# A change to a kernel

A Trainium2 kernel in raw Bass. Each change is traced through the code before it is run; then its result is given, and at the end why.

## The inputs

From the reference program:

~~~python
D_MODEL = 1024
BATCH = 1
SEQ = 1024
DEPTH = 2
DEC_BATCH = 8
DEC_SEQ = 8
PAST_LEN = 8192
PAGE_SIZE = 128
N_EVEN = (DEPTH + 1) // 2
N_ODD = DEPTH // 2
HG_HEADS = 4
HG_KDIM = 128
HG_VDIM = D_MODEL // 2 // HG_HEADS
HG_QDIM = HG_HEADS * HG_KDIM
HG_WIDTH = HG_HEADS * HG_VDIM
MLA_HEADS = 4
QK_NOPE = 128
QK_ROPE = 64
V_HEAD = 128
Q_LORA = 384
KV_LORA = 256
LAT_DIM = KV_LORA + QK_ROPE
MLA_WIDTH = MLA_HEADS * V_HEAD
MLA_SCALE = (QK_NOPE + QK_ROPE) ** -0.5
ROPE_THETA = 10000.0
Q_BLOCK = 128
NEG_BIG = -1e30
TINY = 1e-30
GLA_HEADS = 4
GLA_KEY = D_MODEL // 2
GLA_VAL = D_MODEL
GLA_HK = GLA_KEY // GLA_HEADS
GLA_HV = GLA_VAL // GLA_HEADS
GATE_RANK = 16
GATE_TAU = 16.0
D_FF = 4 * D_MODEL
CHUNK = 64
EPS = 1e-6
EVEN_SPLIT = [HG_QDIM, HG_QDIM, HG_WIDTH, HG_WIDTH, Q_LORA, KV_LORA, QK_ROPE]
EVEN_COLS = sum(EVEN_SPLIT)
ODD_SPLIT = [GLA_KEY, GLA_KEY, GLA_VAL, GLA_VAL, GATE_RANK]
ODD_COLS = sum(ODD_SPLIT)
kernel_name = 'hybrid_hgrn2_mla_gla_decode_step'
~~~

The reference program's inputs, by name, type and shape:

~~~text
x_prompt: float32 [1, 1024, 1024]
x_sample: float32 [8, 8, 1024]
cache_mla: float32 [1, 640, 128, 320]
state_hgrn: float32 [1, 8, 4, 128, 128]
state_gla: float32 [1, 8, 4, 128, 256]
page_table: int32 [8, 64]
norm_mix: float32 [2, 1024]
norm_mlp: float32 [2, 1024]
norm_final: float32 [1024]
w_in_even: float32 [1, 1024, 2752]
lower_bounds: float32 [1, 512]
hgrn_norm: float32 [1, 128]
q_norm: float32 [1, 384]
w_uq: float32 [1, 384, 768]
kv_norm: float32 [1, 256]
w_uk: float32 [1, 4, 256, 128]
w_uv: float32 [1, 4, 256, 128]
w_out_even: float32 [1, 1024, 1024]
w_in_odd: float32 [1, 1024, 3088]
w_alpha2: float32 [1, 16, 512]
b_alpha: float32 [1, 512]
gla_norm: float32 [1, 256]
w_out_odd: float32 [1, 1024, 1024]
w_up: float32 [2, 1024, 4096]
w_down: float32 [2, 4096, 1024]
~~~

## The kernel

This version passes the check below. Parts that the changes do not touch are left out, as marked.

~~~python
import math
from contextlib import ExitStack
import numpy as np
import concourse.bass as bass
from concourse import mybir
F32 = mybir.dt.float32
F32R = mybir.dt.float32r
I32 = mybir.dt.int32
ACT = mybir.ActivationFunctionType
ALU = mybir.AluOpType
AX = mybir.AxisListType
P = 128
D = 1024
KD = D // P
SEQ = 1024
NB, TS = 8, 8
NS = NB * TS
T = SEQ + NS
HEADS = 4
# ... lines 20 to 33 left out
LEVELS = [1, 2, 4, 8, 16, 32, 64]
# ... lines 35 to 60 left out
    def sem(self, name):
        self.sems.append(self.nc.alloc_semaphore(f"{self.name}_{name}"))
        return self.sems[-1]
# ... lines 64 to 67 left out
    def block(self):
        return self.stack.enter_context(self.nc.Block())
# ... lines 70 to 101 stand in the diff
    return pe.matmul(out, w_lo, x_hi, start=False, stop=last, skip_group_check=onto)
def keep_running(pe, K, bank, count):
# ... lines 104 to 108 left out
def load_stage(nc, K, following, second):
    with Stage(nc, "load", K.used) as s:
# ... lines 111 to 117 left out
        def _(sp):
            load_following(sp, K, following, K.first_in)
            fetch(sp, 1)
            sp.dma_start(K.acc[:, 0:KD * P].rearrange("p (k n) -> p k n", n=P), second).then_inc(K.second_in, 16)
# ... lines 122 to 134 left out
def store_stage(nc, K):
    with Stage(nc, "store", K.used) as s:
# ... lines 137 to 141 left out
        turned, squared, rooted, inverted, normed = (s.sem(n) for n in ("turned", "squared", "rooted", "inverted", "normed"))
# ... lines 143 to 149 left out
        def _(pe):
            for tile in range(TILES):
                if tile >= 4:
                    pe.wait_ge(normed, tile - 3)
# ... lines 154 to 169 left out
        def _(dve):
            dve.wait_ge(weight_in, 16)
            for tile in range(TILES):
# ... lines 173 to 178 left out
                dve.scalar_tensor_tensor(out=y[0:n, tile % 4, :], in0=tp[tile % 4][0:n], scalar=rstd[0:n, tile:tile + 1],
                                         in1=weight[0:n, :], op0=ALU.mult, op1=ALU.mult).then_inc(normed, 1)
        @block.sync
        def _(sp):
            sp.dma_start(weight[:], K.norm_final.rearrange("(a d) -> a d", a=1).broadcast_to([P, D])).then_inc(weight_in, 16)
            for tile in range(TILES):
                sp.wait_ge(normed, tile + 1)
# ... lines 186 to 246 left out
class FirstWeights:
# ... lines 248 to 250 left out
    def half(self, i):
        return [v[:, i * 512:(i + 1) * 512] for v in self.views]
# ... lines 253 to 281 left out
    for step in range(KD + LAG):
# ... lines 283 to 301 left out
def mlp_stage(nc, K, name, norm, w_up, w_down, following):
    PAIRS, HALF = FF // (2 * P), T // 2
    C = HALF // 2
# ... lines 305 to 317 left out
    STEPS = STEPS_UP + len(DOWN)
# ... lines 319 to 325 left out
    with Stage(nc, name, K.used) as s:
# ... lines 327 to 335 left out
        X = [s.ps(f"X{i}", [P, 2, 512]) for i in range(2)]
        Y, Z = s.ps("Y", [P, 2, 512]), s.ps("Z", [P, 2, 512])
# ... lines 338 to 424 left out
        FIRST_FORMS = {1: (0, 0), 2: (1, 0), 3: (1, 1), B12: (0, 1)}
# ... lines 426 to 493 left out
        def _(act):
# ... lines 495 to 518 left out
            def x_high(p):
                n = place[p]
                for kt in range(4):
                    if p in FIRST_FORMS:
                        odd, half = FIRST_FORMS[p]
                        k = 2 * kt + odd
                        act.activation(f_hi[:, n, kt, :], x_part(k, half), ACT.Copy, scale=w_norm(k)).then_inc(xhi_done, 1)
# ... lines 526 to 686 left out
        def _(dve):
# ... lines 688 to 691 left out
            def x_low(p):
                n = place[p]
                for kt in range(4):
                    dve.wait_ge(xhi_done, 4 * HIGHS.index(p) + kt + 1)
                    if p in FIRST_FORMS:
                        odd, half = FIRST_FORMS[p]
# ... lines 698 to 703 left out
            def plain_out(m, n):
                part = PARTS[n]
                bank, b, half = {"11": (X[0], b11, 0), "21": (Y, b21, 0), "12": (Z, b12, 1), "22": (X[1], b22, 1)}[part]
# ... lines 707 to 723 left out
            def c_relu(m, p):
                b, half, n = {2: (b11, 0, 0), 7: (b22, 1, 1), 3: (b12, 1, 2)}[p]
# ... lines 726 to 756 left out
            def down_add(v, p):
                i = step_down[v, p]
                g = v % GROUPS
                bank, k, half = {1: (X[v % 2], 0, 0), 2: (Y, 0, 0), 6: (X[v % 2], 0, 1), 5: (Z, 1, 1), 7: (X[v % 2], 1, 1),
# ... lines 761 to 944 left out
def even_stage(nc, K, M):
# ... lines 946 to 956 left out
    with Stage(nc, "even", K.used) as s:
# ... lines 958 to 960 left out
        bank = [[s.ps(f"bank{i}{c}", [P, 512]) for c in range(NC)] for i in range(2)]
# ... lines 962 to 978 left out
        first = FirstWeights(s, K.first, *(v[:, 0].rearrange("p k n -> p (k n)") for v in (w_hi, w_lo)), hi_done, lo_done)
        s.take_over([K.const_in, K.first_in, K.second_in, *K.x_in])
        second = K.acc[:, 0:KD * P].rearrange("p (k n) -> p k n", n=P)
# ... lines 982 to 1016 left out
        def _(act):
            def split(g):
                i = g % 2
                act.activation(w_hi[:, i, :, :], second if g == 1 else raw[i], ACT.Copy).then_inc(hi_done, 1)
# ... lines 1021 to 1072 left out
        def _(dve):
            first.low(dve, 0)
            for k in range(KD):
# ... lines 1076 to 1079 left out
                if k == 3:
                    dve.wait_ge(hi_done, 2)
                    dve.tensor_tensor(w_lo[:, 1, :, :], second, r32(w_hi[:, 1, :, :]), ALU.subtract).then_inc(lo_done, 1)
# ... lines 1083 to 1168 left out
def latent_stage(nc, K, M):
# ... lines 1170 to 1189 left out
    with Stage(nc, "latent", K.used) as s:
# ... lines 1191 to 1207 left out
        def wait_filled(eng, name):
            eng.wait_ge(filled, at[name] + 1)
        def wait_read(eng, name):
            eng.wait_ge(read_dve if USES[at[name]][1] == "D" else read_act, read_at[name])
        def pairs(ap):
# ... lines 1213 to 1222 left out
        def _(pool):
            s.clear_used()
            for k in range(3):
                pool.wait_ge(whi_done, 2 * k + 2)
                pool.tensor_tensor(w_lo[:, k, 0:4, :], M.w_uq[:, k, :, 0:P], r32(w_hi[:, k, 0:4, :]), ALU.subtract)
                pool.tensor_tensor(pairs(w_lo[:, k:k + 1, 4:6, :]), M.w_uq[:, k:k + 1, :, P:192],
                                   pairs(r32(w_hi[:, k:k + 1, 4:6, :])), ALU.subtract).then_inc(wlo_done, 1)
        @block.tensor
        def _(pe):
# ... lines 1232 to 1241 left out
            def queries(g):
# ... lines 1243 to 1307 left out
        def _(act):
            def copy(o, x):
                return act.activation(o, x, ACT.Copy)
            for k in range(3):
                copy(w_hi[:, k, 0:4, :], M.w_uq[:, k, :, 0:P]).then_inc(whi_done, 1)
                copy(pairs(w_hi[:, k:k + 1, 4:6, :]), M.w_uq[:, k:k + 1, :, P:192]).then_inc(whi_done, 1)
# ... lines 1314 to 1406 left out
    if step in M.TWICE:
        ask(M.COME - 1, M.kd_more, M.kd_more_in)
def prompt_attention_stage(nc, K, M):
# ... lines 1410 to 1417 left out
    with Stage(nc, "pattn", K.used) as s:
# ... lines 1419 to 1423 left out
        S = [s.ps(f"S{i}", [P, SEQ]) for i in range(2)]
# ... lines 1425 to 1431 left out
        M.levels = K.first[:].bitcast(I32).rearrange("p (l t) -> p l t", l=len(LEVELS) + 1)
# ... lines 1433 to 1441 left out
        def _(sp):
            sp.dma_start(pages[:], K.page_table.broadcast_to([P, NB * PAGES])).then_inc(table_in, 16)
# ... lines 1444 to 1450 left out
            sp.dma_start(M.levels, K.c_levels).then_inc(ends, 16)
# ... lines 1452 to 1598 left out
def even_mix_stage(nc, K, M, following):
    Q = HEADS * TS
    GR, BL = 4, 4
    STEPS = NB * PAGES // (GR * BL)
# ... lines 1603 to 1608 left out
        return 5 if step in M.TWICE else 8
# ... lines 1610 to 1615 left out
    C = SEQ // P
    L, LS, UC = len(LEVELS) + 1, 4, 4
    SLOTS = 2 * STEPS // HEADS
    LEAD = 4
# ... lines 1620 to 1622 left out
    def banks_in_order():
        uses = [(("k", 0, u), "D" if u in DVE_UNITS else "A") for u in range(units(0))]
        def of_slot(slot):
            for h in range(HEADS):
                own = slot + LEAD - SLOTS * h
# ... lines 1628 to 1639 left out
        for step in range(STEPS):
# ... lines 1641 to 1655 left out
    def sigmoids_at(step):
        return any(2 * step + LEAD - SLOTS * h == 14 for h in range(HEADS))
    with Stage(nc, "mix", K.used) as s:
        lat = s.sb("lat", [P, RING - M.AHEAD, ROWF])
        keys = s.sb("keys", [P, 3 * 5 * 256])
# ... lines 1661 to 1668 left out
        hq, logf, hk, hb, soft, q_dec = (K.xT[:, i, :] for i in (M.HQ, M.LOGF, M.HK, M.HB, 4, 5))
        x = [K.xT[:, 6, :], K.xT[:, 7, :]]
        gate_sig, ho = x
        dec = s.sb("dec", [P, 2, T])
        sq, rstd = dec[:, 0, :], dec[:, 1, :]
# ... lines 1674 to 1679 stand in the diff
        levels, starts, own = M.levels, K.acc, s.sb("own", [NS, NB])
        M.kd_more, M.kd_more_in = s.sb("kd_more", [P, 4, LAT]), s.sem("kd_more_in")
        last_dec = s.sb("last_dec", [P, C + NB])
# ... lines 1683 to 1688 stand in the diff
        mask_in, table_in = s.sem("mask_in"), s.sem("table_in")
        kd_in = M.kd_in
# ... lines 1691 to 1705 left out
            "q_silu", "q_ready", "logged", "clamped", "b_made", "k_diff", "expb_out", "k_decay"))
        q_dec_made, k_dec_made, diffed, decayed, x_made, paired, a_out = (s.sem(n) for n in (
# ... lines 1708 to 1714 stand in the diff
            return slice(base + h * P, base + (h + 1) * P)
        def half(ap, m, second):
            n = ap.shape[-1]
            return ap.rearrange("p (n m) -> p n m", m=2 * m)[:, :, m:2 * m] if second else \
                ap.rearrange("p (n m) -> p n m", m=2 * m)[:, :, 0:m]
        def width(n):
            return T if n + 1 < LS else SEQ
# ... lines 1722 to 1743 left out
        def _(sp):
# ... lines 1745 to 1750 left out
            def store_o(h):
                sp.wait_ge(final, h + 1)
# ... lines 1753 to 1763 left out
            def output_gate(h):
                if h:
                    sp.wait_ge(final, h)
                sp.dma_start(gate[:], K.z[row(Z_G, h), :]).then_inc(gate_in, 16)
            def next_query(h):
                sp.wait_ge(x_made, 7 * h + 7)
                sp.wait_ge(paired, L * h + 1)
# ... lines 1771 to 1801 left out
            for n in range(-LEAD, 0):
# ... lines 1803 to 1808 left out
            sp.wait_ge(a_out, L * HEADS)
            load_following(sp, K, following, following_in)
            sp.wait_ge(x_made, 7 * HEADS)
            sp.wait_ge(paired, L * HEADS)
# ... lines 1813 to 1817 left out
            for h, free in enumerate((None, None, (h_valued, 2 * HEADS), (gate_made, HEADS))):
# ... lines 1819 to 1827 left out
        def _(pool):
# ... lines 1829 to 1840 left out
            def difference(h, n):
# ... lines 1842 to 1845 left out
                if n == 1 and h:
                    pool.wait_ge(normed, h)
                if n >= 2:
                    pool.wait_ge(x_made, 7 * h + n - 1)
                w, d = width(n), LEVELS[n]
                blocks = hb[:, 0:w].rearrange("p (n m) -> p n m", m=2 * d)
                pool.tensor_tensor(dec[:, n % 2, 0:w].rearrange("p (n m) -> p n m", m=2 * d), blocks,
                                   blocks[:, :, d - 1:d].broadcast_to([P, w // (2 * d), 2 * d]),
                                   ALU.subtract).then_inc(diffed, 1)
            def own_values(h):
                pool.wait_ge(*emptied(("v", h, 2)))
                if h:
# ... lines 1858 to 1863 stand in the diff
            def slot(n):
                for h in range(HEADS):
                    own_slot = n + LEAD - SLOTS * h
                    if own_slot == -1 and h:
                        prepare_q(h)
                    if 4 <= own_slot <= 10:
                        difference(h, own_slot - 4)
# ... lines 1871 to 1876 stand in the diff
                pool.wait_ge(M.o_stored[i], 16 * HEADS // 2)
            pool.memset(a[:], 0.0).then_inc(cleared, 1)
            pool.wait_ge(h_const, 16)
            fetch(2)
            for n in range(-2 - LEAD, 0):
# ... lines 1882 to 1889 left out
        def _(pe):
# ... lines 1891 to 1906 left out
            def score(step):
# ... lines 1908 to 1915 left out
                def part(odd, c, j, rows):
                    out = S[j * Q:(j + 1) * Q, odd, 0:256]
                    first, last = rows is not None, rows is None and c == (1 if not odd else LAST_FULL[j in turned_groups(M, step)])
                    rows = rows or slice(0, P)
# ... lines 1920 to 1927 left out
                    return pe.matmul(out, q[rows, f, b, :], keys[rows, col:col + 256], start=first, stop=last)
                for j in range(GR):
                    part(0, 2, j, slice(0, ROPE))
                for j in range(GR):
                    part(1, 2 if j in turned_groups(M, step) else 0, j, slice(ROPE, P))
# ... lines 1933 to 1945 left out
            def value(step):
# ... lines 1947 to 1951 left out
                for h in range(HEADS):
                    if 2 * (step + 1) == SLOTS * h + 16 - LEAD:
                        pe.wait_ge(h_o_out, h + 1)
                    if h and 2 * (step + 1) == SLOTS * h + 4 - LEAD:
                        pe.wait_ge(a_out, L * h + 1)
                for r in range(BL):
                    for j in range(GR):
                        row = r * (KV_LORA if j in turned_groups(M, step) else LAT)
                        end = pe.matmul(O[j * Q:(j + 1) * Q, 0:KV_LORA], pT[:, place[r], j * Q:(j + 1) * Q],
                                        latents(step, j)[:, row:row + KV_LORA], start=(r == 0), stop=(r == BL - 1))
# ... lines 1962 to 1970 left out
            def level(h, li):
                if li == 0:
                    if h:
                        pe.wait_ge(k_ready, h)
                        pe.wait_ge(q_ready, h)
                        pe.wait_ge(h_o_out, h)
# ... lines 1977 to 1991 stand in the diff
                b = bank(("U", h, n))
                pe.wait_ge(*emptied(("v", h, 2)))
                pe.wait_ge(*emptied(("d", h, 2)))
                for c in range(UC):
                    end = pe.matmul(b[:, c * P:(c + 1) * P], k_tok[:, n * UC + c, :], v_tok[:, n * UC + c, :],
                                    start=True, stop=True)
# ... lines 1998 to 2003 stand in the diff
                    end = pe.matmul(HB[:, c, :], v_tok[:, c, :], a[:, c, :], start=True, stop=(c == 0))
                    if c:
                        end = pe.matmul(HB[:, c, :], state[:, c - 1, :], q_dec[:, c * P:(c + 1) * P], start=False, stop=True)
                end.then_inc(h_valued, 1)
                pe.wait_ge(s0_in, 16 * h + 16)
                pe.wait_ge(gathered, (SLOTS * h + 14 - LEAD) // 2)
                pe.matmul(o_sample, v_tok[0:NS, C, :], a[0:NS, C, 0:NS], start=True, stop=False)
                for bi in range(NB):
                    t = slice(bi * TS, (bi + 1) * TS)
                    end = pe.matmul(o_sample[:, t], s0[:, bi, :], q_dec[:, SEQ + bi * TS:SEQ + (bi + 1) * TS], start=False,
                                    stop=(bi == NB - 1))
                end.then_inc(h_valued, 1)
# ... lines 2016 to 2027 left out
            def slot(n):
                for h in range(HEADS):
                    own_slot = n + LEAD - SLOTS * h
                    if own_slot == first_level_at(h):
                        level(h, 0)
                    if 7 <= own_slot <= 13:
                        level(h, own_slot - 6)
# ... lines 2035 to 2058 left out
            for step in range(STEPS):
                later = step + 1 < STEPS
# ... lines 2061 to 2064 left out
                if later:
# ... lines 2066 to 2076 left out
        def _(act):
            def copy_keys(step, u):
# ... lines 2079 to 2082 left out
                act.activation(keys[:, u * 512:u * 512 + w], bank_of(("k", step, u))[:, 0:w], ACT.Copy).then_inc(read_act, 1)
# ... lines 2084 to 2100 left out
            def sigmoids(h):
                if h:
                    act.wait_ge(f_in, 16 * h)
                if h:
                    act.wait_ge(x_made, 7 * h)
                    act.wait_ge(k_dec_made, h)
                    act.wait_ge(paired, L * (h - 1) + 1)
# ... lines 2108 to 2114 left out
            def gate_sigmoid(h):
                act.wait_ge(gate_in, 16 * h + 16)
                act.wait_ge(paired, L * h + L)
# ... lines 2118 to 2121 left out
            def decay_forms(h):
                if h:
                    act.wait_ge(b_made, h)
                    act.wait_ge(h_valued, 2 * h)
# ... lines 2126 to 2129 left out
            def decays(h, n):
# ... lines 2131 to 2133 left out
                act.activation(half(d, LEVELS[n], True), half(d, LEVELS[n], True), ACT.Exp).then_inc(decayed, 1)
# ... lines 2135 to 2143 left out
            def copy_values(h):
                if h:
                    act.wait_ge(h_valued, 2 * h)
# ... lines 2147 to 2152 left out
            def head_out(h):
                act.wait_ge(a_out, L * h + L)
                act.wait_ge(h_valued, 2 * h + 1)
                act.activation(ho[:, 0:SEQ], HB[:].rearrange("p c t -> p (c t)"), ACT.Copy)
                act.activation(sq[:, 0:SEQ], HB[:].rearrange("p c t -> p (c t)"), ACT.Square)
                act.wait_ge(h_valued, 2 * h + 2)
# ... lines 2159 to 2165 left out
            def root(h):
                act.wait_ge(*emptied(("m", h, NC - 1)))
                act.activation(rstd, rstd, ACT.Exp, scale=-0.5).then_inc(rstd_out, 1)
# ... lines 2169 to 2217 left out
            for step in range(STEPS):
                later = step + 1 < STEPS
# ... lines 2220 to 2225 left out
                early = 4 if sigmoids_at(step) else 2
# ... lines 2227 to 2236 left out
        def _(dve):
            def copy_keys(step, u):
# ... lines 2239 to 2242 left out
                dve.tensor_copy(keys[:, u * 512:u * 512 + w], bank_of(("k", step, u))[:, 0:w]).then_inc(read_dve, 1)
# ... lines 2244 to 2254 left out
            def gather(step):
                col, before = slice(step, step + 1), slice(step - 1, step)
# ... lines 2257 to 2281 left out
            def to_chunk_end(h):
# ... lines 2283 to 2285 left out
                for t0, t1, w in ((0, SEQ, P), (SEQ, T, TS)):
                    bl = hb[:, t0:t1].rearrange("p (n m) -> p n m", m=w)
                    end = dve.tensor_tensor(soft[:, t0:t1].rearrange("p (n m) -> p n m", m=w),
                                            bl[:, :, w - 1:w].broadcast_to([P, (t1 - t0) // w, w]), bl, ALU.subtract)
                end.then_inc(k_diff, 1)
            def decayed_queries(h):
# ... lines 2292 to 2295 left out
                dve.tensor_copy(last_dec[:, C:C + NB], q_dec[:, SEQ + TS - 1:T:TS]).then_inc(last_made, 1)
                dve.wait_ge(last_made, h + 1)
# ... lines 2298 to 2303 left out
            def scale(h, n):
                d, w, z = LEVELS[n], width(n), n % 2
                dve.wait_ge(decayed, 7 * h + n + 1)
                if n == 0 and h:
                    dve.wait_ge(gate_made, h)
                if n == 1 and h:
                    dve.wait_ge(ho_stored, 16 * h)
                if n >= 2:
                    dve.wait_ge(paired, L * h + n)
                dve.tensor_tensor(half(x[z][:, 0:w], d, False), half(dec[:, z, 0:w], d, False),
                                  half(hk[:, 0:w], d, False), ALU.mult)
                dve.tensor_tensor(half(x[z][:, 0:w], d, True), half(dec[:, z, 0:w], d, True),
                                  half(hq[:, 0:w], d, True), ALU.mult).then_inc(x_made, 1)
            def keep(h, li):
                dve.wait_ge(paired, L * h + li + 1)
# ... lines 2319 to 2335 stand in the diff
                if li == 0:
                    dve.copy_predicated(a[0:NS, C, 0:NS], levels[0:NS, 0, 0:NS], pair[0]).then_inc(a_out, 1)
                    return
                d = LEVELS[li - 1]
                dve.copy_predicated(half(a[0:NS, C, 0:NS], d, True), half(levels[0:NS, li, 0:NS], d, True),
                                    half(pair[li % 2], d, True)).then_inc(a_out, 1)
            def states(h, n):
                dve.wait_ge(*filled(("U", h, n)))
                b = bank_of(("U", h, n))
                if n == 0 and h:
                    dve.wait_ge(state_stored, 16 * h)
                    dve.wait_ge(h_valued, 2 * h)
# ... lines 2348 to 2356 left out
            def sample_states(h):
                dve.wait_ge(h_valued, 2 * h + 2)
# ... lines 2359 to 2367 left out
            def normalise(h):
                dve.wait_ge(rstd_out, h + 1)
                dve.wait_ge(h_o_out, h + 1)
                dve.scalar_tensor_tensor(out=ho, in0=ho, scalar=w_norm[:, 0:1], in1=rstd, op0=ALU.mult, op1=ALU.mult
                                         ).then_inc(normed, 1)
            def apply_gate(h):
                dve.wait_ge(gate_made, h + 1)
                dve.wait_ge(normed, h + 1)
                dve.tensor_tensor(ho, ho, gate[:], ALU.mult).then_inc(final, 1)
            def slot(n):
                for h in range(HEADS):
                    own_slot = n + LEAD - SLOTS * h
# ... lines 2380 to 2391 left out
                for h in range(HEADS):
                    if n + LEAD - SLOTS * h == 19:
                        apply_gate(h)
            def keep_slot(n):
                for h in range(HEADS):
                    own_slot = n + LEAD - SLOTS * h
# ... lines 2398 to 2449 left out
            for step in range(STEPS):
                later = step + 1 < STEPS
# ... lines 2452 to 2466 left out
def odd_stage(nc, K, G, following):
# ... lines 2468 to 2480 left out
    LS = 4
# ... lines 2482 to 2500 left out
    with Stage(nc, "odd", K.used) as s:
# ... lines 2502 to 2504 left out
        bank = [[s.ps(f"bank{i}{c}", [P, 512]) for c in range(NC)] for i in range(2)]
# ... lines 2506 to 2524 left out
        diffed, decayed, form_made, last_made, scan_in = (s.sem(n) for n in (
# ... lines 2526 to 2528 left out
        first = FirstWeights(s, K.first, *(v[:, 0].rearrange("p k n -> p (k n)") for v in (w_hi, w_lo)), hi_done, lo_done)
        block = s.block()
        wv = K.w_in_odd[0].rearrange("(k p) n -> p k n", p=P)
        def half(ap, m, second):
            return ap.rearrange("p (n m) -> p n m", m=2 * m)[:, :, m:2 * m] if second else \
                ap.rearrange("p (n m) -> p n m", m=2 * m)[:, :, 0:m]
# ... lines 2535 to 2543 left out
        def _(sp):
# ... lines 2545 to 2558 left out
            def load_scan():
# ... lines 2560 to 2568 left out
                sp.dma_start(G.levels, K.c_levels).then_inc(scan_in, 16)
# ... lines 2570 to 2596 left out
        def _(act):
# ... lines 2598 to 2611 left out
            def decay(h, n):
# ... lines 2613 to 2622 left out
                act.activation(half(d, LEVELS[n], True), half(d, LEVELS[n], True), ACT.Exp).then_inc(decayed, 1)
# ... lines 2624 to 2652 left out
        def _(dve):
# ... lines 2654 to 2694 left out
            def scale(h, n):
# ... lines 2696 to 2702 left out
                if n == Q_DEC:
                    C = SEQ // P
                    dve.tensor_copy(last_dec[:, h, 0:C], d[:, P - 1:SEQ:P])
                    dve.tensor_copy(last_dec[:, h, C:C + NB], d[:, SEQ + TS - 1:T:TS]).then_inc(last_made, 1)
                    dve.wait_ge(last_made, h + 1)
# ... lines 2708 to 2711 left out
                dve.tensor_tensor(half(d, m, True), half(d, m, True), half(q[:, 0:w], m, True), ALU.mult).then_inc(form_made, 1)
# ... lines 2713 to 2720 left out
        def _(pool):
            s.clear_used()
            def split(g):
                i = g % 2
                if g == GATE:
                    pool.wait_ge(raw_in[i], 16 * (g // 2 + i))
                    pool.tensor_tensor(w_gate[:, :, 0:GATE_RANK], raw[i][:, :, 0:GATE_RANK],
                                       K.norms[:, 2, :].unsqueeze(2).broadcast_to([P, KD, GATE_RANK]), ALU.mult).then_inc(lo_done, 1)
# ... lines 2729 to 2802 left out
def gla_stage(nc, K, G):
    VC = 2
    V = VC * P
    C = SEQ // P
    L, LS = len(LEVELS) + 1, 4
    ITEMS, FB, RB = L + 1, G.FB, 5
    QW = 32
    K_DEC, Q_DEC = len(LEVELS), len(LEVELS) + 1
    UC = 512 // V
    SLOTS = L
# ... lines 2813 to 2824 left out
    def banks_in_order():
        uses = []
        for p in range(HEADS + 1):
            for i in range(SLOTS):
# ... lines 2829 to 2832 left out
                if p and i == sample_slot(p):
                    uses.append((("os", p - 1, 0), "A"))
# ... lines 2835 to 2851 left out
    with Stage(nc, "gla", K.used) as s:
        f = G.f
        v, early_gate = s.sb("v", [P, VC, T]), s.sb("gate", [P, VC, T])
        k_dec, q_dec = s.sb("k_dec", [P, T]), s.sb("q_dec", [P, T + QW - TS])
        o_turned = s.sb("o_turned", [P, 2, V])
# ... lines 2857 to 2867 stand in the diff
        norm_in, cleared, own4_made = s.sem("norm_in"), s.sem("cleared"), s.sem("own4_made")
        k_in, v_in, q_in, gate_in, s0_in = (s.sem(n) for n in ("k_in", "v_in", "q_in", "gate_in", "s0_in"))
# ... lines 2870 to 2876 stand in the diff
        block = s.block()
        def half(ap, m, second):
            return ap.rearrange("p (n m) -> p n m", m=2 * m)[:, :, m:2 * m] if second else \
                ap.rearrange("p (n m) -> p n m", m=2 * m)[:, :, 0:m]
# ... lines 2881 to 2888 left out
        def wait_filled(eng, name):
            eng.wait_ge(filled, at[name] + 1)
# ... lines 2891 to 2898 left out
        def rows(base, h, width=P):
            return slice(base + h * width, base + (h + 1) * width)
        @block.sync
        def _(sp):
            def load_item(h, i):
                n = ITEMS * h + i
                before_h, before = divmod(n - FB, ITEMS)
                sp.wait_ge(paired, L * before_h + max(before - 1, 0) + 1)
                if i < 2:
                    dst, src = item(h, i), K.z[rows((G_K, G_Q)[i], h), :]
                else:
                    w = T if i - 1 < LS else SEQ
# ... lines 2911 to 2919 left out
            def load_queries(h):
                if h:
                    sp.wait_ge(filled, at["os", h - 1, 0] + 1)
                sp.dma_start(q_dec[:, 0:T], K.forms[h, Q_DEC, :, :]).then_inc(q_in, 16)
            def load_gate(h):
                if h + 1 == HEADS:
                    sp.wait_ge(paired, L * HEADS)
                elif h:
                    sp.wait_ge(final, VC * h)
# ... lines 2929 to 2943 left out
            for p in range(HEADS + 1):
                for i in range(SLOTS):
# ... lines 2946 to 2959 left out
        def _(pool):
# ... lines 2961 to 2967 left out
            def own_values(h):
# ... lines 2969 to 2972 left out
                else:
                    for sem, value in zip(G.z_out, G.z_stored):
# ... lines 2975 to 2980 stand in the diff
                sq = sq_of(h)
                pool.tensor_tensor(sq[:, 0, :], sq[:, 0, :], sq[:, 1, :], ALU.add).then_inc(o_summed, 1)
# ... lines 2983 to 2987 left out
                pool.dma_start(K.gla_sample[:, h, :, :].rearrange("b k v -> k b v"), s0[:, h % 2, :, :]).then_inc(s0_stored[h % 2], 16)
            for p in range(HEADS + 1):
# ... lines 2990 to 2995 stand in the diff
                        store_s0(p - 1)
                    if i == 7 and p < HEADS:
# ... lines 2998 to 3003 left out
        def _(pe):
# ... lines 3005 to 3008 left out
            def level(h, li):
                if li == 0:
                    wait_item(pe, h, 0)
                    wait_item(pe, h, 1)
                    first, second = item(h, 0), item(h, 1)
# ... lines 3014 to 3023 stand in the diff
                pe.wait_ge(k_in, 16 * h + 16)
# ... lines 3025 to 3050 left out
            def values(h, part):
# ... lines 3052 to 3057 stand in the diff
                    out, of = b[:, n * P:(n + 1) * P], slice(vc * P, (vc + 1) * P)
# ... lines 3059 to 3074 left out
            def sample_values(h):
                b = bank(("os", h, 0))
                pe.wait_ge(a_out, L * h + L)
                wait_read(pe, ("oq", h, 0))
                own_rows = K.ident[:].rearrange("p (j n) -> p j n", n=QW)[:, :, 0:TS]
                for vc in range(VC):
                    out, of = b[:, vc * NS:(vc + 1) * NS], slice(vc * P, (vc + 1) * P)
# ... lines 3082 to 3098 left out
            for p in range(HEADS + 1):
                for i in range(SLOTS):
                    if p and i == sample_slot(p):
                        sample_queries(p - 1)
                    if p < HEADS:
                        level(p, i)
# ... lines 3105 to 3120 left out
        def _(act):
            def value_out(h, part):
# ... lines 3123 to 3127 left out
                if part == 0 and 2 <= h < HEADS - 1:
                    act.wait_ge(final, VC * (h - 1))
                act.activation(o_of(h)[:, vc, t], b[:], ACT.Copy).then_inc(o_read, 1)
                act.activation(sq_of(h)[:, vc, t], b[:], ACT.Square).then_inc(read_act, 1)
            def sample_out(h):
                b = bank_of(("os", h, 0))[:, 0:VC * NS].rearrange("p (c t) -> p c t", c=VC)
                wait_filled(act, ("os", h, 0))
                if h == HEADS - 1:
                    act.wait_ge(paired, L * HEADS)
                act.activation(o_of(h)[:, :, SEQ:T], b, ACT.Copy)
                act.activation(sq_of(h)[:, :, SEQ:T], b, ACT.Square).then_inc(read_act, 1)
                wait_read(act, ("os", h, 0))
# ... lines 3140 to 3151 left out
            def copy_values(h):
                if h:
                    wait_filled(act, ("os", h - 1, 0))
# ... lines 3155 to 3163 left out
            def gate_silu(h):
                act.wait_ge(*((last_gate_in, 16) if h + 1 == HEADS else (gate_in, 16 * h + 16)))
                act.activation(gate_of(h)[:], gate_of(h)[:], ACT.Silu).then_inc(gate_made, 1)
            def roots(h):
                if h:
                    act.wait_ge(normed, VC * h)
# ... lines 3170 to 3174 left out
                act.activation(rstd[:], rstd[:], ACT.Exp, scale=-0.5).then_inc(rstd_out, 1)
            def queries_out(h):
                wait_filled(act, ("oq", h, 0))
                if h:
                    wait_filled(act, ("os", h - 1, 0))
                act.activation(o_turned[:].rearrange("p m v -> p (m v)"), bank_of(("oq", h, 0))[:], ACT.Copy).then_inc(read_act, 1)
            for p in range(HEADS + 1):
                for i in range(SLOTS):
# ... lines 3183 to 3194 left out
                    if 0 < p < HEADS and i == 7:
                        roots(p - 1)
        @block.vector
        def _(dve):
            def keep(h, li):
                dve.wait_ge(paired, L * h + li + 1)
                a_h = a[:, h % 2, :, :]
                if li == 0:
                    if h >= 2:
# ... lines 3204 to 3215 stand in the diff
                end.then_inc(a_out, 1)
            def states(h, groups):
# ... lines 3218 to 3234 left out
            def sample_states(h):
                wait_filled(dve, ("os", h, 0))
# ... lines 3237 to 3247 left out
            def normalise(h):
                dve.wait_ge(rstd_out, h + 1)
                dve.wait_ge(o_read, 5 * h + 5)
                dve.wait_ge(norm_in, 16)
                for c in range(VC):
                    dve.scalar_tensor_tensor(out=o_of(h)[:, c, :], in0=o_of(h)[:, c, :], scalar=w_norm[:, c:c + 1],
                                             in1=rstd[:], op0=ALU.mult, op1=ALU.mult).then_inc(normed, 1)
            def apply_gate(h):
                dve.wait_ge(gate_made, h + 1)
                for c in range(VC):
                    dve.wait_ge(normed, VC * h + c + 1)
                    dve.tensor_tensor(K.xT[:, VC * h + c, :], o_of(h)[:, c, :], gate_of(h)[:, c, :], ALU.mult).then_inc(final, 1)
            def sum_last_squares():
                sq = G.last_sq
                wait_read(dve, ("o", HEADS - 1, 2))
                for t in (slice(0, 512), slice(SEQ, T)):
                    dve.tensor_tensor(sq[:, 0, t], sq[:, 0, t], sq[:, 1, t], ALU.add)
            for p in range(HEADS + 1):
                for i in range(SLOTS):
# ... lines 3267 to 3277 left out
def even_out_stage(nc, K, M, following):
# ... lines 3279 to 3284 left out
    with Stage(nc, "evenout", K.used) as s:
# ... lines 3286 to 3294 left out
        bank = [[s.ps(f"bank{i}{c}", [P, 512]) for c in range(NC)] for i in range(2)]
# ... lines 3296 to 3304 left out
        first = FirstWeights(s, K.first, *(v[:, 0].rearrange("p k n -> p (k n)") for v in (w_hi, w_lo)), hi_done, lo_done)
# ... lines 3306 to 3377 left out
        def _(dve):
# ... lines 3379 to 3388 left out
            dve.tensor_tensor(part[:].rearrange("b (j q) -> b j q", q=Q), maxima,
                              top[:].unsqueeze(1).broadcast_to([NB, GR + 1, Q]), ALU.subtract).then_inc(merged, 1)
# ... lines 3391 to 3399 left out
            dve.tensor_tensor(weight[:].rearrange("b (j q) -> b j q", q=Q), weight[:].rearrange("b (j q) -> b j q", q=Q),
                              total[:, 1:2, :].broadcast_to([NB, GR + 1, Q]), ALU.mult).then_inc(weighed, 1)
# ... lines 3402 to 3407 left out
            dve.tensor_tensor(sel[:], M.fold[:].unsqueeze(1).broadcast_to([P, NB, Q]),
                              share[:].unsqueeze(2).broadcast_to([P, NB, Q]), ALU.mult).then_inc(shared, 1)
# ... lines 3410 to 3432 left out
        def _(pe):
# ... lines 3434 to 3439 left out
            def early(g, k):
# ... lines 3441 to 3508 left out
def odd_out_stage(nc, K, G, following):
    N, VC, LAST = KD, 2, 6
    V = VC * P
    with Stage(nc, "oddout", K.used) as s:
# ... lines 3513 to 3515 left out
        bank = [[s.ps(f"bank{i}{c}", [P, 512]) for c in range(NC)] for i in range(2)]
# ... lines 3517 to 3522 left out
        o_summed, mean_made, logged, rstd_out, normed, final = (s.sem(n) for n in (
            "o_summed", "mean_made", "logged", "rstd_out", "normed", "final"))
        first = FirstWeights(s, K.first, *(v[:, 0].rearrange("p k n -> p (k n)") for v in (w_hi, w_lo)), hi_done, lo_done)
# ... lines 3526 to 3557 left out
        def _(act):
            def high(k):
                if k >= LAST:
                    act.wait_ge(final, k - LAST + 1)
# ... lines 3562 to 3581 left out
            act.activation(G.rstd[:], G.rstd[:], ACT.Exp, scale=-0.5).then_inc(rstd_out, 1)
# ... lines 3583 to 3590 left out
        def _(dve):
# ... lines 3592 to 3594 left out
            def normalise(c):
                dve.scalar_tensor_tensor(out=o[:, c, :], in0=o[:, c, :], scalar=G.w_norm[:, c:c + 1],
                                         in1=G.rstd[:], op0=ALU.mult, op1=ALU.mult).then_inc(normed, 1)
            def gate(c):
                dve.wait_ge(normed, c + 1)
                dve.tensor_tensor(K.xT[:, LAST + c, :], o[:, c, :], G.last_gate[:, c, :], ALU.mult).then_inc(final, 1)
# ... lines 3601 to 3608 left out
            dve.wait_ge(rstd_out, 1)
# ... lines 3610 to 3674 left out
        M.HQ, M.LOGF, M.HK, M.HB, M.SIG = 0, 1, 2, 3, 6
# ... lines 3676 to 3694 left out
def second_mixer(nc, K, between, following):
    with ExitStack() as stack:
# ... lines 3697 to 3702 left out
        L = len(LEVELS) + 1
        G.levels = G.starts[:, 0:L * P].bitcast(I32).rearrange("p (l t) -> p l t", l=L)
# ... lines 3705 to 3717 left out
        K.first, K.acc = keep("first", [P, KD * P]), keep("acc", [P, T])
# ... lines 3719 to 3730 left out
def constants():
# ... lines 3732 to 3741 left out
    causal = np.where(t <= s, 0, NEG).astype(f)
    tok, row = np.arange(NS), np.arange(HEADS * TS)
# ... lines 3744 to 3749 stand in the diff
    return dict(c_ident=np.eye(P, dtype=f), c_cos=cos, c_sin=sin, c_rot=rot, c_causal=causal,
                c_newmask=np.where(seen, 0, NEG).astype(f), c_levels=np.stack(pairs, 1).astype(np.int32),
# ... lines 3752 to 3768 left out
def bind(nc, a, o):
# ... lines 3770 to 3785 left out
    K.forms = nc.dram_tensor("forms", [HEADS, len(LEVELS) + 2, P, T], F32, kind="Internal").ap()
# ... lines 3787 to 3808 left out
~~~

## The check

Each version is built for the chip and then run in the instruction-level simulator with its race detector on. The run must end, and the outputs must be finite and agree with the reference within bounds. A version can fail by a data race, a semaphore race, a deadlock, NaN or inf, wrong values, a read of memory that it has not written, or a refusal by the build. The simulator fills memory that was never written with NaN and refuses most reads of bytes that still belong to an earlier tile.

## Change 1, to the kernel above

~~~diff
--- before.py
+++ after.py
@@ -70,32 +70,36 @@
 def r32(ap):
     return ap.bitcast(F32)
 HALVES = [slice(0, P // 2), slice(P // 2, P)]
-def pair_products(pe, HB, first, second, widest):
+def level_banks(HB):
+    flat = HB.rearrange("p c t -> p (c t)")
+    return [flat[:, i * 512:(i + 1) * 512].rearrange("p (c t) -> p c t", t=P // 2) for i in range(2)]
+def pair_products(pe, bank, first, second, li):
     for c in range(SEQ // P):
-        if widest:
+        if li == len(LEVELS):
             keys, queries = (slice(c * P + b.start, c * P + b.stop) for b in HALVES)
-            end = pe.matmul(HB[HALVES[0], c, HALVES[1]], first[:, keys], second[:, queries], start=True, stop=True)
+            end = pe.matmul(bank[HALVES[0], c, :], first[:, keys], second[:, queries], start=True, stop=True)
         else:
             for b in HALVES:
                 t = slice(c * P + b.start, c * P + b.stop)
-                end = pe.matmul(HB[b, c, b], first[:, t], second[:, t], start=True, stop=True)
+                end = pe.matmul(bank[b, c, :], first[:, t], second[:, t], start=True, stop=True)
     return end
-def keep_pairs(dve, a, levels, HB, li):
+def keep_pairs(dve, a, narrow, levels, bank, li):
     C = SEQ // P
     if li == 0:
-        for b in HALVES:
-            end = dve.copy_predicated(a[b, 0:C, b], levels[b, 0:1, b].broadcast_to([P // 2, C, P // 2]), HB[b, :, b])
-        return end
+        return dve.copy_predicated(narrow, levels[:, 0:1, HALVES[0]].broadcast_to([P, C, P // 2]), bank)
     if li == len(LEVELS):
-        return dve.tensor_copy(a[HALVES[0], 0:C, HALVES[1]], HB[HALVES[0], :, HALVES[1]])
+        return dve.tensor_copy(a[HALVES[0], 0:C, HALVES[1]], bank[HALVES[0]])
     d = LEVELS[li - 1]
     n = P // 2 // (2 * d)
     def later(ap):
         return ap.rearrange("p c (n m) -> p c n m", m=2 * d)[:, :, :, d:2 * d]
-    for b in HALVES:
-        end = dve.copy_predicated(later(a[b, 0:C, b]), later(levels[b, li:li + 1, b]).broadcast_to([P // 2, C, n, d]),
-                                  later(HB[b, :, b]))
-    return end
+    return dve.copy_predicated(later(narrow), later(levels[:, li:li + 1, HALVES[0]]).broadcast_to([P, C, n, d]),
+                               later(bank))
+def spread_pairs(pool, narrow, a, spread, h):
+    early, late = HALVES
+    pool.tensor_copy(a[late, 0:SEQ // P, late], narrow[late]).then_inc(spread, 1)
+    pool.wait_ge(spread, 2 * h + 1)
+    pool.memset(narrow[late], 0.0).then_inc(spread, 1)
 def mm3(pe, out, w_hi, w_lo, x_hi, x_lo, first, last, onto=False):
     pe.matmul(out, w_hi, x_hi, start=first, stop=False, skip_group_check=onto)
     pe.matmul(out, w_hi, x_lo, start=False, stop=False, skip_group_check=onto)
@@ -1674,6 +1678,7 @@
         values, gate = s.sb("values", [P, T]), s.sb("gate", [P, T])
         k_tok, v_tok = s.sb("k_tok", [P, C + 1, P]), s.sb("v_tok", [P, C + 1, P])
         a = s.sb("a", [P, C + 1, P])
+        narrow = a[:, 0:C, HALVES[0]]
         state, s0 = s.sb("state", [P, C, P]), s.sb("s0", [P, NB, P])
         v_own = s.sb("v_own", [NS, NB, P])
         pages = nc.alloc_sbuf_tensor_at("mix_pages", [P, NB * P], I32, offset=nc.sbuf_base - 4 * NB * P)[NS:NS + 1, 0:NB * PAGES]
@@ -1683,6 +1688,7 @@
         w_norm, lb = s.sb("w_norm", [P, 1]), M.lb
         KB = [s.ps(f"KB{i}", [P, 512]) for i in range(KT)]
         S, O, HB = s.ps("S", [P, 2, 512]), s.ps("O", [P, 512]), s.ps("HB", [P, C, P])
+        level_bank = level_banks(HB)
         S_both = S[:, :, 0:256]
         pair = [O[0:NS, 256:256 + NS], O[0:NS, 256 + NS:256 + 2 * NS]]
         o_sample = O[:, 256 + 2 * NS:256 + 3 * NS]
@@ -1708,7 +1714,7 @@
             "q_dec_made", "k_dec_made", "diffed", "decayed", "x_made", "paired", "a_out"))
         s_made, h_valued, h_o_out, rstd_out, own_made, us_out = (s.sem(n) for n in (
             "s_made", "h_valued", "h_o_out", "rstd_out", "own_made", "us_out"))
-        gate_made, normed, final, last_made = (s.sem(n) for n in ("gate_made", "normed", "final", "last_made"))
+        gate_made, normed, final, last_made, spread = (s.sem(n) for n in ("gate_made", "normed", "final", "last_made", "spread"))
         s.take_over(M.o_stored)
         block = s.block()
         def row(base, h):
@@ -1858,6 +1864,11 @@
                     pool.wait_ge(*filled(("S", h - 1, 1)))
                 pool.tensor_tensor(v_own[:], v_tok[0:NS, C:C + 1, :].broadcast_to([NS, NB, P]),
                                    own[:].unsqueeze(2).broadcast_to([NS, NB, P]), ALU.mult).then_inc(own_made, 1)
+            def spread_out(h):
+                pool.wait_ge(a_out, L * h + L - 1)
+                if h:
+                    pool.wait_ge(h_valued, 2 * h)
+                spread_pairs(pool, narrow, a, spread, h)
             def gate_silu(h):
                 pool.wait_ge(gate_sigged, h + 1)
                 pool.tensor_tensor(gate[:], gate[:], gate_sig, ALU.mult).then_inc(gate_made, 1)
@@ -1871,6 +1882,7 @@
                     if own_slot == 11:
                         own_values(h)
                     if own_slot == 14:
+                        spread_out(h)
                         gate_silu(h)
             fetch(1)
             for i in range(2):
@@ -1977,15 +1989,16 @@
                     first, second = hk, hq
                 else:
                     pe.wait_ge(x_made, 7 * h + li)
-                    pe.wait_ge(a_out, L * h + li)
+                    if L * h + li > 1:
+                        pe.wait_ge(a_out, L * h + li - 1)
                     first = second = x[(li - 1) % 2]
-                for c in range(C):
-                    t = slice(c * P, (c + 1) * P)
-                    end = pe.matmul(HB[:, c, :], first[:, t], second[:, t], start=True, stop=True)
+                end = pair_products(pe, level_bank[li % 2], first, second, li)
                 if li < LS:
                     before = SLOTS * h - LEAD - 1 + (6 + li if li else first_level_at(h))
                     if before // 2:
                         pe.wait_ge(gathered, before // 2)
+                    if li:
+                        pe.wait_ge(a_out, L * h + li)
                     end = pe.matmul(pair[li % 2], first[:, SEQ:T], second[:, SEQ:T], start=True, stop=True)
                 end.then_inc(paired, 1)
             def chunk_states(h, n):
@@ -1998,6 +2011,7 @@
                 end.then_inc(turned, 1)
             def head_values(h):
                 pe.wait_ge(a_out, L * h + L)
+                pe.wait_ge(spread, 2 * h + 2)
                 pe.wait_ge(s_made, C * h + C)
                 pe.wait_ge(q_dec_made, h + 1)
                 for c in range(C):
@@ -2319,17 +2333,11 @@
                 if li == 0:
                     if h:
                         dve.wait_ge(h_valued, 2 * h)
-                    for g in range(2):
-                        dve.copy_predicated(a[:, 4 * g:4 * g + 4, :], levels[:, 0:1, :].broadcast_to([P, 4, P]),
-                                            HB[:, 4 * g:4 * g + 4, :])
+                        dve.wait_ge(spread, 2 * h)
+                    keep_pairs(dve, a, narrow, levels, level_bank[0], 0)
                     return
-                d = LEVELS[li - 1]
-                n = P // (2 * d)
                 dve.wait_ge(a_out, L * h + li)
-                end = dve.copy_predicated(
-                    a[:, 0:C, :].rearrange("p c (n m) -> p c n m", m=2 * d)[:, :, :, d:2 * d],
-                    half(levels[:, li, :], d, True).unsqueeze(1).broadcast_to([P, C, n, d]),
-                    HB[:].rearrange("p c (n m) -> p c n m", m=2 * d)[:, :, :, d:2 * d])
+                end = keep_pairs(dve, a, narrow, levels, level_bank[li % 2], li)
                 if li >= LS:
                     end.then_inc(a_out, 1)
             def keep_pair(h, li):
@@ -2857,11 +2865,13 @@
         early_o, early_sq, rstd = s.sb("o", [P, 2, VC, T]), s.sb("sq", [P, VC, T]), G.rstd
         k_tok, v_tok = s.sb("k_tok", [P, C + 1, P]), s.sb("v_tok", [P, C + 1, V])
         a = s.sb("a", [P, 2, C + 1, P])
+        narrow = [a[:, i, 0:C, HALVES[0]] for i in range(2)]
         state, s0 = s.sb("state", [P, C, V]), s.sb("s0", [P, 2, NB, V])
         v_own = s.sb("v_own", [NS, 4, V])
         levels, own, last_dec = G.levels, G.own, G.last_dec
         own4, w_norm = s.sb("own4", [NS, 4]), G.w_norm
         HB, PB = s.ps("HB", [P, C, P]), s.ps("PB", [P, 512])
+        level_bank = level_banks(HB)
         ring = [s.ps(f"R{i}", [P, 512]) for i in range(RB)]
         pair = [PB[0:NS, 0:NS], PB[0:NS, NS:2 * NS]]
         f_in = [s.sem(f"f_in{i}") for i in range(FB)]
@@ -2870,7 +2880,7 @@
         filled, read_act, read_dve = s.sem("filled"), s.sem("read_act"), s.sem("read_dve")
         paired, a_out, s_made, o_read, o_summed, own_made, us_made = (s.sem(n) for n in (
             "paired", "a_out", "s_made", "o_read", "o_summed", "own_made", "us_made"))
-        rstd_out, gate_made, normed, final = (s.sem(n) for n in ("rstd_out", "gate_made", "normed", "final"))
+        rstd_out, gate_made, normed, final, spread = (s.sem(n) for n in ("rstd_out", "gate_made", "normed", "final", "spread"))
         state_stored = s.sem("state_stored")
         s0_stored, last_gate_in = [s.sem(f"s0_stored{i}") for i in range(2)], s.sem("last_gate_in")
         s.take_over(G.z_out)
@@ -2975,6 +2985,11 @@
                         pool.wait_ge(sem, value)
                 pool.tensor_tensor(v_own[:], v_tok[0:NS, C:C + 1, :].broadcast_to([NS, 4, V]),
                                    own4[:].unsqueeze(2).broadcast_to([NS, 4, V]), ALU.mult).then_inc(own_made, 1)
+            def spread_out(h):
+                pool.wait_ge(a_out, L * h + L - 1)
+                if h >= 2:
+                    wait_filled(pool, ("os", h - 2, 0))
+                spread_pairs(pool, narrow[h % 2], a[:, h % 2], spread, h)
             def sum_squares(h):
                 pool.wait_ge(o_read, 5 * h + 5)
                 wait_read(pool, ("o", h, 3))
@@ -2990,6 +3005,8 @@
                 for i in range(SLOTS):
                     if 0 < p < HEADS and i == 5:
                         sum_squares(p - 1)
+                    if p < HEADS and i == L - 1:
+                        spread_out(p)
                     if p < HEADS and i == min(slot_of("v", p) + 1, SLOTS - 1):
                         own_values(p)
                     if p and i == update_slot(p) + (2 if p < HEADS else 0):
@@ -3014,10 +3031,12 @@
                 else:
                     wait_item(pe, h, li + 1)
                     first = second = item(h, li + 1)
-                if L * h + li:
-                    pe.wait_ge(a_out, L * h + li)
-                end = pair_products(pe, HB, first, second, li == L - 1)
+                if L * h + li > 1:
+                    pe.wait_ge(a_out, L * h + li - 1)
+                end = pair_products(pe, level_bank[li % 2], first, second, li)
                 if li < LS:
+                    if L * h + li:
+                        pe.wait_ge(a_out, L * h + li)
                     end = pe.matmul(pair[li % 2], first[:, SEQ:T], second[:, SEQ:T], start=True, stop=True)
                 end.then_inc(paired, 1)
             def turn_keys(h):
@@ -3052,6 +3071,7 @@
                 vc, side = part // 2, part % 2
                 b = bank(("o", h, part))
                 pe.wait_ge(a_out, L * h + L)
+                pe.wait_ge(spread, 2 * h + 2)
                 pe.wait_ge(q_in, 16 * h + 16)
                 for n in range(4):
                     c = 4 * side + n
@@ -3204,12 +3224,14 @@
                         wait_filled(dve, ("os", h - 2, 0))
                     else:
                         dve.wait_ge(cleared, h + 1)
-                    keep_pairs(dve, a_h, levels, HB, 0)
+                    if h >= 2:
+                        dve.wait_ge(spread, 2 * h - 2)
+                    keep_pairs(dve, a_h, narrow[h % 2], levels, level_bank[0], 0)
                     dve.copy_predicated(a_h[0:NS, C, 0:NS], levels[0:NS, 0, 0:NS], pair[0]).then_inc(a_out, 1)
                     return
                 d = LEVELS[li - 1]
                 dve.wait_ge(a_out, L * h + li)
-                end = keep_pairs(dve, a_h, levels, HB, li)
+                end = keep_pairs(dve, a_h, narrow[h % 2], levels, level_bank[li % 2], li)
                 if li < LS:
                     end = dve.copy_predicated(half(a_h[0:NS, C, 0:NS], d, True), half(levels[0:NS, li, 0:NS], d, True),
                                               half(pair[li % 2], d, True))
@@ -3744,6 +3766,8 @@
     seen = ((tok[None, None, :] // TS == np.arange(NB)[None, :, None])
             & (tok[None, None, :] % TS <= (row % TS)[:, None, None]))
     pairs = [s == t] + [(s // (2 * m) == t // (2 * m)) & (s % (2 * m) < m) & (t % (2 * m) >= m) for m in LEVELS]
+    for level in pairs[:-1]:
+        level[P // 2:, :P // 2] = level[P // 2:, P // 2:]
     starts = np.ones((P, T), f)
     starts[:, 0:SEQ:P] = 0
     starts[:, SEQ::TS] = 0
~~~

### Trace

1. The diff, hunk by hunk.
- Helpers: `level_banks` cuts HB into two views [P, 8, 64], one per PSUM bank. `pair_products` writes `bank[b, c, :]`. `keep_pairs` writes `narrow` on all 128 partitions. The new `spread_pairs` (GpSimd) copies `narrow[late]` to `a[late, :, late]`, then zeroes `narrow[late]`; it increments `spread` twice.
- mix: `narrow`, `level_bank`, semaphore `spread`, `spread_out` at own_slot 14.
- mix `level`: the `a_out` wait drops by one; a new `a_out` wait precedes the `pair` matmul. `head_values` and `keep` wait on `spread`.
- gla: the same names; `spread_out(p)` at i == 7; the same waits in `level`, `values`, `keep`.
- constants: levels 0 to 6 get their late diagonal block copied into columns 0:64.

2. Shapes and banks. HB is [P, 8, 128] fp32, 4096 bytes per partition, so two banks. Each view has 512 columns, one bank: li even uses bank 0, li odd bank 1, li = 7 bank 1. Outputs are [64, 64] at partition 0 or 64; both operands span 128 partitions, so these are column tiles, which the Trainium skill's PSUM page allows in one bank. Each is a single start/stop matmul, so cleared written-bits cost nothing. All new GpSimd operands are SBUF and start at partition 64, copy and memset both on 64..127.

3. Values. Does the mask fit `narrow`? Rows 0:64, columns 0:64 are untouched; rows 64:128 now hold the late diagonal block, with s and t both shifted by 64, a multiple of 2d for d up to 32. `later` picks the second half of each 2d block in both. Level 7 stays unchanged and is copied without a mask. `pairs[:-1]` are fresh arrays, and the sample mask `levels[0:NS, li, 0:NS]` lies in the untouched corner. After the spread, `a[late, c, early]` is zero and `a[late, c, late]` holds the kept pairs with zeros below. `a` is first written by `pool.memset(a[:], 0.0)` in mix. The values agree with the old layout.

4. mix, TensorE against VectorE on HB. `a_out` gains one per level, L = 8 per head. Level li waits for `8h + li - 1`, which covers keeps 0..li-2, and keep li-2 is the last reader of the same bank. For h = 0: li = 1 has no wait and bank 1 is unused by keeps so far; li = 2 waits for 1, `keep_pair(0, 0)`, which follows `keep(0, 0)` on the in-order vector queue. li = 7 waits for 6. For h = 1, li = 1 waits for 8; li = 0 earlier waited `h_o_out >= h`, covering ScalarE's read of both HB banks in `head_out`. Keep li reads bank li % 2 after `paired`, while TensorE writes the other bank. No collision on HB.

5. mix, bank O. The `pair` matmul for li = 1..3 waits `a_out >= 8h + li`, the old value, so the earlier `keep_pair` reads of O are finished. `value` writes O too; only its wait `a_out >= L * h + 1` and the `gathered` waits are printed, and those are unchanged. The old wait stood before the HB matmuls and still stands before anything later on the queue for li < 4. For li = 4..7 later matmuls lose only the order after keep li-1; at li = 4 that is `keep_pair(h, 3)`, a read of O at columns 320:384, partitions 0..63. Level 4 runs at own_slot 10 and now waits for `8h + 3` instead of `8h + 4`. Can a following `value` write of `O[:, 0:256]` overlap `keep_pair(h, 3)`? The lines that order `value` against the vector queue (1947 to 1951) and the placement of `keep_pair` (2398 to 2449) are left out. `value` for a step must follow `gather` of the previous step, a vector reader of O, so an order through the vector queue is likely but not printed. This stays open.

6. mix, the spread. `spread_out(h)` waits `a_out >= 8h + 7`, keeps 0..6, the last writers of `narrow`. Keep 7 writes `a[early, :, late]` on partitions 0..63, disjoint from GpSimd's 64..127. The copy overwrites `a[late, :, late]`, read by `head_values(h-1)`: `h_valued >= 2h` closes it. The memset waits `spread >= 2h + 1`, the copy's completion. `head_values` waits `2h + 2`; `keep(h, 0)` waits `spread >= 2h` before writing `narrow` again. `spread` has one incrementing engine, and values run 1, 2 up to 7, 8.

7. mix, deadlock. At own_slot 14 GpSimd blocks until keep 6, which needs level 6 (TensorE own_slot 12), `scale(h, 5)` and `difference(h, 5)` (GpSimd own_slot 9), all earlier. The next instruction `gate_silu(h)` already waits on `gate_sigged`, which needs `paired >= 8h + 8`, level 7, which in the old code needed `a_out >= 8h + 7`. So GpSimd already blocked at this point on exactly that count, and likewise on `h_valued >= 2h`, from an earlier head. `head_values` now depends on GpSimd reaching own_slot 14 (n = 32h + 10, step 5 for h = 0); its slot is left out, but it follows keep 7, and `value` waits on `h_o_out` at own_slot 16. GpSimd's `fetch` calls before that slot wait on lines left out; no cycle shows in the printed ones.

8. gla, banks. Level li waits `8h + li - 1`. h = 1, li = 0 waits for 7: keep(0, 6), bank 0, correct; keep(0, 7) may still read bank 1, and li = 1 waits for 8. The `pair` matmul into PB keeps the old wait `8h + li`, so PB's reads by earlier keeps are over. Level 4 touches only HB while keep 3 reads PB. No other writer of PB or HB is printed.

9. gla, the spread. `a` has two copies by h % 2. The copy overwrites data read by `values(h-2)`; `wait_filled(("os", h-2, 0))` is the wait `keep` uses for its own overwrite of `a_h`. `keep(h, 0)` for h = 2 waits `spread >= 2`, the memset of head 0; h = 3 waits for 4. For h < 2 `cleared` orders the first write, and the clearing precedes the spread on GpSimd through `a_out`. `values(h)` waits `2h + 2`.

10. gla, deadlock. In slot (p, 7) `spread_out(p)` needs keep(p, 6), and for p >= 1 it stands before `own_values(p)`. Its dependencies are level(p, 6) and vector work of slots up to there. Consumers of `own_made` for head p and `values(p)` come after level(p, 7) or in round p+1, since `values` waits `a_out >= 8h + 8`. The slot functions are left out; slot order on the printed lines gives no cycle.

11. Weighing. No fault is certain. Banks, masks and counts close. The riskiest new access is GpSimd's copy and memset of `narrow[late]`, closed by `pool.wait_ge(a_out, L * h + L - 1)` and `pe.wait_ge(spread, 2 * h + 2)`. The open point is step 5, a possible conflict on bank O resting on unseen lines. The forecast is a pass.

Verdict before the run: it passes the check (chance of passing: 66 in 100).

### Result

The version failed with a data race.

~~~text
PsumBankConflict: PSUM bank conflict (core 0): PE WRITE(mix_O) and the earlier DVE READ(mix_O) both use PSUM bank 5, partitions 0-31, and nothing orders them: the earlier instruction is DVE instruction #372 and engine PE is only synchronized with DVE instructions through #370.
Prior Instruction I-12274 : DVE CopyPredicated out=[dt.float32@mix_a_set+1028:[[1152, 64], [8, 8], [1, 4]]] in=[dt.int32@first_set+388:[[1024, 64], [8, 8], [1, 4]], dt.float32@mix_O_set+324:[[512, 64], [8, 8], [1, 4]]]  update:S[mix_a_out]++1
Current Instruction I-7935 :  PE Matmult wait:S[mix_gathered]>=2 out=[dt.float32@mix_O_set:[[512, 32], [1, 256]]] in=[dt.float32@mix_lat_set+5120:[[10240, 128], [1, 256]], dt.float32@mix_pT_set:[[512, 128], [1, 32]]] start_tensor_calc=True stop_tensor_calc=False tile_size=(128, 32) tile_position=(0, 0) 
~~~

## Trying a fix

Step 5 found it: DVE #372 is `keep_pair(0, 3)`, since `first_set+388` is 3 * 128 + 4 and `mix_O_set+324` lies in `pair[1]`. PE, ordered only through #370, starts `value` on `mix_O`. A repair must give back level 4's count, 8h + 4, before later writes to O.

~~~diff
--- before.py
+++ after.py
@@ -2002,4 +2002,6 @@
                     end = pe.matmul(pair[li % 2], first[:, SEQ:T], second[:, SEQ:T], start=True, stop=True)
                 end.then_inc(paired, 1)
+                if li == LS:
+                    pe.wait_ge(a_out, L * h + li)
             def chunk_states(h, n):
                 b = bank(("U", h, n))
~~~

The new wait follows level 4's products, so HB keeps its alternation, and everything later on the TensorE queue comes after `keep_pair(h, 3)`. The earlier kernel waited for the same 8h + 4 just before those products, so no new cycle is expected. Levels 5 to 7 follow keeps that read only HB. The remaining risk is a fault that this one hid, in the spread or its place in the slots. Chance of passing: 84 in 100.

The patched version failed with a data race.

~~~text
RaceCondition: Serialization hazard (Pool instruction with Q7 core 4 reading SBUF partitions 64-79 then Pool instruction with Q7 core 0 reading SBUF partitions 64-79): the earlier instruction completes at semaphore $149 >= 32 and engine Pool has only waited for $149 >= 16 when the current instruction issues; two Q7 cores both reading, or both writing, the same 16 SBUF partitions at the same time can corrupt data and hang the Pool engine (seen on trn2 hardware). Make the Pool engine wait for the earlier instruction's completion before it issues the current one.
Earlier instruction:
[cut]
~~~

### A second try, on top of the first

The bank conflict no longer shows; a fault it hid does. `spread_pairs` starts its GpSimd operands at `narrow[late]`, partition 64, so Q7 core 0 serves 64-79. An operand starting at partition 0 gives them to core 4. The earlier instruction is cut; counts of 16 and 32 suggest, likely, a `fetch` gather whose second use of $149 the Pool never awaits. `a_out` does not order it. `gate_silu(h)` repeats the slip after the memset, with no wait on `spread`; gla's `own_values` and `sum_squares` risk it too. What serves here is completion of each neighbouring Pool instruction whose operands give the same partitions to a different core, partly on unprinted semaphores, or an engine without Q7 cores. VectorE suits: before level 7 `keep` already waits for 8h + 7 and earlier for the readers of `a`. The narrow products and masks stay.

~~~diff
--- before.py
+++ after.py
@@ -96,9 +96,9 @@
     return dve.copy_predicated(later(narrow), later(levels[:, li:li + 1, HALVES[0]]).broadcast_to([P, C, n, d]),
                                later(bank))
-def spread_pairs(pool, narrow, a, spread, h):
+def spread_pairs(dve, narrow, a, spread, h):
     early, late = HALVES
-    pool.tensor_copy(a[late, 0:SEQ // P, late], narrow[late]).then_inc(spread, 1)
-    pool.wait_ge(spread, 2 * h + 1)
-    pool.memset(narrow[late], 0.0).then_inc(spread, 1)
+    dve.tensor_copy(a[late, 0:SEQ // P, late], narrow[late]).then_inc(spread, 1)
+    dve.wait_ge(spread, 2 * h + 1)
+    dve.memset(narrow[late], 0.0).then_inc(spread, 1)
 def mm3(pe, out, w_hi, w_lo, x_hi, x_lo, first, last, onto=False):
     pe.matmul(out, w_hi, x_hi, start=first, stop=False, skip_group_check=onto)
@@ -1865,9 +1865,4 @@
                 pool.tensor_tensor(v_own[:], v_tok[0:NS, C:C + 1, :].broadcast_to([NS, NB, P]),
                                    own[:].unsqueeze(2).broadcast_to([NS, NB, P]), ALU.mult).then_inc(own_made, 1)
-            def spread_out(h):
-                pool.wait_ge(a_out, L * h + L - 1)
-                if h:
-                    pool.wait_ge(h_valued, 2 * h)
-                spread_pairs(pool, narrow, a, spread, h)
             def gate_silu(h):
                 pool.wait_ge(gate_sigged, h + 1)
@@ -1883,5 +1878,4 @@
                         own_values(h)
                     if own_slot == 14:
-                        spread_out(h)
                         gate_silu(h)
             fetch(1)
@@ -2340,4 +2334,6 @@
                     return
                 dve.wait_ge(a_out, L * h + li)
+                if li == L - 1:
+                    spread_pairs(dve, narrow, a, spread, h)
                 end = keep_pairs(dve, a, narrow, levels, level_bank[li % 2], li)
                 if li >= LS:
@@ -2988,9 +2984,4 @@
                 pool.tensor_tensor(v_own[:], v_tok[0:NS, C:C + 1, :].broadcast_to([NS, 4, V]),
                                    own4[:].unsqueeze(2).broadcast_to([NS, 4, V]), ALU.mult).then_inc(own_made, 1)
-            def spread_out(h):
-                pool.wait_ge(a_out, L * h + L - 1)
-                if h >= 2:
-                    wait_filled(pool, ("os", h - 2, 0))
-                spread_pairs(pool, narrow[h % 2], a[:, h % 2], spread, h)
             def sum_squares(h):
                 pool.wait_ge(o_read, 5 * h + 5)
@@ -3008,6 +2999,4 @@
                     if 0 < p < HEADS and i == 5:
                         sum_squares(p - 1)
-                    if p < HEADS and i == L - 1:
-                        spread_out(p)
                     if p < HEADS and i == min(slot_of("v", p) + 1, SLOTS - 1):
                         own_values(p)
@@ -3227,6 +3216,6 @@
                     else:
                         dve.wait_ge(cleared, h + 1)
-                    if h >= 2:
-                        dve.wait_ge(spread, 2 * h - 2)
+                    if h:
+                        dve.wait_ge(spread, 2 * h)
                     keep_pairs(dve, a_h, narrow[h % 2], levels, level_bank[0], 0)
                     dve.copy_predicated(a_h[0:NS, C, 0:NS], levels[0:NS, 0, 0:NS], pair[0]).then_inc(a_out, 1)
@@ -3234,4 +3223,6 @@
                 d = LEVELS[li - 1]
                 dve.wait_ge(a_out, L * h + li)
+                if li == L - 1:
+                    spread_pairs(dve, narrow[h % 2], a_h, spread, h)
                 end = keep_pairs(dve, a_h, narrow[h % 2], levels, level_bank[li % 2], li)
                 if li < LS:
~~~

No GpSimd operand of the change starts at partition 64 any more, so its Q7 conflicts are gone in both stages. The copy and memset follow the wait for 8h + 7 on the queue that wrote `narrow`, and `spread` keeps its counts; gla's wait becomes 2h, always already issued by VectorE. No new cross-engine wait can deadlock. A further hidden order lost between TensorE and VectorE remains possible, in left-out lines. Chance of passing: 85 in 100.

The patched version passed the check.

The run confirms both repairs together; the mix and gla parts of the last patch were not tested apart, and the patched version was not run on a chip. It cures both faults and gives up running the spread on GpSimd. That the earlier instruction is a `fetch` is a guess at left-out lines, and "never awaits" is more than the message says: the Pool had not waited for 32 when the current instruction issued. The current instruction is cut as well; that it belongs to the spread is inferred from core 0 serving partitions 64-79, and the pass after the spread left GpSimd fits that. "gla's `own_values` and `sum_squares` risk it too" is half false: `own_values` works on `v_tok[0:NS]`, partitions 0 to 63, outside `narrow[late]`.

## Why change 1 failed

The first rule comes from the Trainium skill's page "PSUM — Partial Sum Buffer": two engines on one bank × quadrant collide even at disjoint columns. Before the change, `pe.wait_ge(a_out, L * h + li)` in `level(h, 4)` protected the later `value` matmuls. The change kept the full wait only under `if li < LS`, which excludes li = 4.

The second rule is about GpSimd. Its cores are counted from the start partition of the operand, so operands with different starts can give the same 16 partitions to two cores. Program order does not hold those cores apart; where both read, or both write, these partitions, the later instruction has to wait for the earlier one's completion. Before the change no printed GpSimd operand in these two stages started at partition 64.

A chip would be harmed by the first fault whenever the two accesses overlap in time: a collision error and wrong reads. The second can corrupt data and hang the Pool engine, as its message says.

The trace in hindsight. Step 5 found the first pair, then leaned on "an order through the vector queue is likely but not printed". The `gathered` wait fell short of that read.

The placement lines are left out, but printed code argued against the assumption. `value` already carries `pe.wait_ge(a_out, L * h + 1)` for the li = 0 read of `pair[0]`, which suggests that `gathered` alone does not cover `keep_pair`. After the change no like wait was printed for the li = 3 read.

The trace missed the second fault. Step 2 noted that copy and memset both lie on 64..127, which compares them only with each other. Step 6 checked data order alone. In mix, `gate_silu(h)` is printed right after the spread and works on `gate` from partition 0, with no wait on `spread`. Step 11 did rank the spread as "the riskiest new access", but called it closed.

Step 7's "n = 32h + 10" is likely false: with PAGES = 8192 / 128 = 64 (definition left out), STEPS = 32 and SLOTS = 16, so n = 16h + 10. Step 5's list of printed waits is also wrong: `value` prints a wait on `h_o_out` too, and no printed line of `value` waits on `gathered`.

To carry over. When a change lowers a TensorE wait to double-buffer one PSUM tensor, list every read that the old value also covered, in other banks too, and check each against the later matmuls into that bank × quadrant. A removed order with no printed replacement should weigh as a likely conflict.
